# A change to a kernel

A Trainium2 kernel in raw Bass. Each change is traced through the code before it is run; then its result is given, and at the end why.

## The inputs

From the reference program:

~~~python
D_MODEL = 1024
BATCH = 1
SEQ = 256
DEPTH = 2
MIX_WIDTH = D_MODEL
GDN_HEADS = 4
GDN_HEAD_DIM = 128
GDN_WIDTH = GDN_HEADS * GDN_HEAD_DIM
GDN_CONV = 4
GDN_CHUNK = 64
NSA_HEADS = 8
NSA_KV_HEADS = 2
NSA_HEAD_DIM = 64
NSA_WIDTH = NSA_HEADS * NSA_HEAD_DIM
NSA_KV_WIDTH = NSA_KV_HEADS * NSA_HEAD_DIM
CMP_LEN = 32
CMP_STRIDE = 16
CMP_HIDDEN = 2 * NSA_HEAD_DIM
SEL_BLOCK = 64
N_SELECT = 16
WINDOW = 512
Q_BLOCK = 128
ROPE_THETA = 500000.0
ROT_DIM = NSA_HEAD_DIM // 4
D_FF = 2816
N_ADA = 9
NORM_EPS = 1e-6
IN_SIZES = (3 * GDN_WIDTH, GDN_WIDTH, GDN_HEADS, GDN_HEADS,
            NSA_WIDTH, NSA_KV_WIDTH, NSA_KV_WIDTH, NSA_KV_WIDTH,
            NSA_KV_WIDTH, NSA_KV_WIDTH, NSA_KV_WIDTH, 3 * NSA_HEADS)
IN_WIDTH = sum(IN_SIZES)
DEPTH_2 = 1
MLA_HEADS = 8
QK_NOPE = 64
QK_ROPE = 32
V_DIM = 64
Q_LORA = 384
KV_LORA = 256
ROPE_BASE = 10000.0
MLA_OUT = MLA_HEADS * V_DIM
RWKV_HEADS = 8
RWKV_HEAD = 64
RWKV_DIM = RWKV_HEADS * RWKV_HEAD
DECAY_LORA = 64
N_DIR = 2
def setup_inputs(seed=0):
    out = dict(first_inputs(seed))
    for name, value in second_inputs(seed + 1).items():
        if name != "x":
            out[name + "_2"] = value
    return out
def setup_inputs(seed=0):
    import zlib
    import numpy as np
    out = dict(_drawn_inputs(seed))
    spreads = {}
    factors = {'gdn_norm_g': 4.202,
     'cmp_pe_k': 4.237,
     'nsa_norm_g': 3.153,
     'norm_mix_g_2': 3.089,
     'q_norm_g_2': 8.0,
     'kv_norm_g_2': 4.82,
     'k_k_2': 25.93,
     'k_a_2': 2.877,
     'lnx_g_2': 43.56,
     'lnx_b_2': 58.6,
     'gate_b_2': 24.249,
     'router_expert_b_2': 51.6,
     'norm_final_g_2': 7.913,
     'norm_ffn_g_2': 8.0,
     'router_group_b_2': 8.0}
    for name, (base, spread) in spreads.items():
        noise = np.random.default_rng([zlib.crc32(name.encode()), seed]).standard_normal(out[name].shape)
        drawn = base * np.exp(spread * noise) if base else spread * noise
        out[name] = __import__('jax').numpy.asarray(drawn.astype(out[name].dtype))
    for name, factor in factors.items():
        out[name] = (out[name] * factor).astype(out[name].dtype)
    return out
~~~

## The kernel

This version passes the check below. Parts that the changes do not touch are left out, as marked.

~~~python
from contextlib import ExitStack
import numpy as np
import concourse.bass as bass
from concourse import mybir
F32 = mybir.dt.float32
I32 = mybir.dt.int32
ALU = mybir.AluOpType
ACT = mybir.ActivationFunctionType
AX_X = mybir.AxisListType.X
P = 128
D = 1024
KT = D // P
T = 256
TT = T // P
DEPTH = 2
# ... lines 16 to 40 left out
INV_SMALL, SUB = 5, 32
# ... lines 42 to 47 left out
for _l in range(DEPTH):
    for _name, _n in (("ffn0", FFN), ("mix", MIX + 8), ("mixout", 8), ("ffn1", FFN)):
        STREAM[_name, _l] = _at
        _at += _n
for _name, _n in (("mla", 6), ("rwkv_a", 4), ("uq", 3), ("ukv", 3), ("rwkv_b", 11), ("gate_a", GATES_A), ("up", 1), ("gate_b", 16 - GATES_A),
                  ("br_mla", 4), ("gu", 1), ("br_rwkv", 4), ("out", 8)):
    STREAM[_name] = _at
    _at += _n
# ... lines 56 to 69 left out
def ada_before(call):
    return sum(n for _, _, n in ADA_CALLS[1:call])
def ada_step(ffn, step):
    first = sum(ADA_CALLS[c][2] for f in range(ffn) for c in FFN_ADA[f]) + sum(ADA_STEPS[ffn][:step])
# ... lines 74 to 81 left out
    earlier = [m for m in NORMS_TO_H if m < n]
    if n in NORMS_SHIFTED and k in by_act:
        return "h_tile_act", len(by_act) * len(earlier) + by_act.index(k) + 1
    before = sum(len(BY_DVE) if m in NORMS_SHIFTED else KT for m in earlier)
# ... lines 86 to 88 left out
for _name, _n in (
    ("c", KT), ("ada_b", DEPTH * ADA), ("norm_g", DEPTH * 3 * KT), ("conv_w", DEPTH * 12 * 4),
    ("a_log", DEPTH * GDN_H), ("dt_bias", DEPTH * GDN_H), ("gdn_norm_g", DEPTH), ("nsa_norm_g", DEPTH),
    ("pe_k", DEPTH * CMP_LEN), ("pe_v", DEPTH * CMP_LEN), ("w2_k", DEPTH * P), ("w2_v", DEPTH * 64),
# ... lines 93 to 95 left out
):
    PARAMS[_name] = (_at, _n)
    _at += _n
# ... lines 99 to 101 left out
for _name, _n in (
# ... lines 103 to 106 left out
    ("inv_masks", 2 * INV_SMALL * SUB), ("ident_sub", SUB), ("wkv_masks", 2 * 3 * P),
):
    CONSTS[_name] = (_at, _n)
    _at += _n
# ... lines 111 to 113 left out
def constants():
# ... lines 115 to 152 left out
    row, col = np.arange(P)[:, None] % SUB, np.arange(SUB)[None, :]
    for direction in range(2):
        for level in range(INV_SMALL):
            b = 1 << level
            early, late = (row, col) if direction == 0 else (col, row)
# ... lines 158 to 165 left out
def pack(x):
# ... lines 167 to 170 left out
    stream = np.zeros((N_CHUNKS + DEPTH * ADA - ADA_FRONT, P, CHUNK), f)
# ... lines 172 to 179 left out
    for call, (l, at, n) in enumerate(ADA_CALLS):
# ... lines 181 to 184 left out
    for l in range(DEPTH):
# ... lines 186 to 231 left out
    two = lambda v: np.concatenate([v, v], -1)
    p = {
        "c": feat(x["c"]), "ada_b": feat(x["ada_b"]), "norm_g": feat(x["norm_g"]),
        "conv_w": x["gdn_conv_w"].reshape(DEPTH, 4, 12, P).transpose(3, 0, 2, 1),
# ... lines 236 to 256 left out
def build(nc, weights, experts_up, experts_down, params, consts, x_t, pos, out):
    ctx = ExitStack()
    sems = {}
    def S(name):
        if name not in sems:
            sems[name] = ctx.enter_context(nc.semaphore(name))
        return sems[name]
# ... lines 264 to 268 left out
    xt = sb("xt", [P, KT, T])
# ... lines 270 to 294 left out
        at, n = CONSTS[name]
# ... lines 296 to 299 left out
    def param(name, at=0, n=None):
        first, width = PARAMS[name]
# ... lines 302 to 327 left out
    def setup_act(act):
        act.dma_start(par[:, :], params).then_inc(S("tables_loaded"), 16)
        act.dma_start(cst[:, 0:N_EARLY], consts[:, 0:N_EARLY]).then_inc(S("tables_loaded"), 16)
        act.dma_start(xt[:, :, :], x_t).then_inc(S("x_loaded"), 16)
# ... lines 332 to 369 left out
    def piece_at(slot):
        if slot < 4:
            return window[:, :, slot]
        if slot < 6:
            at = (QUAD * UP_PIECES + QUAD * (slot - 4)) * CHUNK
            return arena[:, at:at + QUAD * CHUNK].rearrange("p (e n) -> p e n", e=QUAD)
        first = 4 * ((slot - 4) % 3)
        return ring[:, first:first + 4].rearrange("p e k n -> p e (k n)")
    SPLIT = 9
    def piece_part(slot, e):
        if slot < SPLIT:
            return piece_at(slot)[:, e]
# ... lines 382 to 441 left out
    def ada_sums_pe(pe, call):
        pe.wait_ge(S("ada_used"), ada_before(call + 1))
        for r, groups, b, _ in ada_rounds(call):
# ... lines 445 to 448 left out
    def ada_turn_pe(pe, call):
        pe.wait_ge(S("mod_rows"), call + 1)
        for r, groups, _, rows in ada_rounds(call):
# ... lines 452 to 465 left out
        call = max(c for c in range(1, len(ADA_CALLS)) if ada_before(c) <= q)
# ... lines 467 to 481 left out
    def mod_dve(dve, call):
        own_dve = own(dve, "dve_step")
        l, at, width = ADA_CALLS[call]
# ... lines 485 to 491 left out
        else:
            dve.wait_ge(S("ada_sums"), call + 1)
            for r, groups, _, _ in ada_rounds(call):
# ... lines 495 to 514 left out
    def square_pair(act, n, b):
        act.wait_ge(S("x_ready"), 4 * (n - 1) + b + 1)
        act.activation(sq[:, 2 * b:2 * b + 2, :], xt[:, 2 * b:2 * b + 2, :], ACT.Square).then_inc(S("sq_ready"), 1)
    def norm_tiles(n):
        return (*range(KT - 2), KT - 1, KT - 2) if n in AFTER_FFN else tuple(range(KT))
    def norm_act(act, n, shift=None, call=None):
        if n in AFTER_BACK:
            act.activation(std[:, 2:3], eps_c, ACT.Sqrt)
        for b in range(3 if n in AFTER_FFN else 0, 5):
# ... lines 524 to 532 left out
            act.activation(squares(n)[:, tiles, :], xt[:, tiles, :], ACT.Square).then_inc(S("sq_ready"), 1)
# ... lines 534 to 553 left out
    def norm_pair_act(act):
        for b in range(3, 5):
# ... lines 556 to 560 left out
            act.activation(sq[:, tiles, :], xt[:, tiles, :], ACT.Square).then_inc(S("sq_ready"), 1 if b < 4 else 6)
# ... lines 562 to 582 left out
    def norm_pair_dve(dve):
# ... lines 584 to 586 left out
        for k in range(KT):
            dve.scalar_tensor_tensor(h[:, k], xt[:, k], pair_gain[:, k:k + 1], ps[:, 5, 0:T], ALU.mult, ALU.mult).then_inc(S("h_tile_dve"), 1)
        dve.wait_ge(S("root_spread"), 8)
        wait_h(dve, 7)
        for k in range(KT):
            ins = dve.scalar_tensor_tensor(xt[:, k], xt[:, k], param("final_g")[:, k:k + 1], ps[:, 4, 0:T], ALU.mult, ALU.mult)
# ... lines 593 to 595 left out
    def warm_pe(pe, count):
        for _ in range(count):
# ... lines 598 to 608 left out
        last = pool.tensor_tensor(sq[:, 0], sq[:, 0], sq[:, 1], ALU.add)
# ... lines 610 to 636 left out
    def spread_pe(pe, n, then=4):
# ... lines 638 to 645 left out
    def norm_dve(dve, n, gain, shift=None, into=None, ada_call=None):
# ... lines 647 to 653 left out
        for k in range(KT):
# ... lines 655 to 657 left out
            ins = dve.scalar_tensor_tensor(to, xt[:, k], gain[:, k:k + 1], root, ALU.mult, ALU.mult)
# ... lines 659 to 848 left out
    def ffn_dve(dve, first, call, base, norm, gate_col):
# ... lines 850 to 852 left out
        pairs = h[:, 0:KT // 2, :].rearrange("p k (c n) -> p c k n", n=P)
        dve.tensor_tensor(h_sums[:, 0:2], in_half(h[:, :, P:T]), pairs, ALU.subtract).then_inc(S("h_sums"), 1)
# ... lines 855 to 912 left out
        def add_one(k, d):
            part = seven[d % 2][:, 2 * (k % 2):2 * (k % 2) + 2].rearrange("p a n -> p (a n)")
            return dve.scalar_tensor_tensor(xt[:, k], part, gate_col[:, k:k + 1], xt[:, k], ALU.mult, ALU.add)
# ... lines 916 to 931 left out
    inv_layer = {"xx": place(20336, 2, 2, 4, SUB), "xs": place(20848, 2, 4, 64), "xt": place(2076, 2, 4, P), "tmp": place(21360, 2, 2, 4, SUB),
                 "p1": place(21360, 2, 4, 64), "lt_sub": place(21872, 2, 4, SUB), "lt": place(9252, 2, 4, P), "lb": place(10276, 4, 4, SUB)}
    inv_lt = inv_layer["lt"]
    def inv_bufs(call):
        if call < DEPTH:
            return inv_layer
        p = call % 2
        return dict(inv_wkv, xt=xt_wkv[p], lt=lt_m0[p].rearrange("p (b m) i j -> p b m i j", b=2)[:, :, :, 0, :])
    inv_masks = const("inv_masks", 2 * INV_SMALL, SUB)
    INV_LB = 2 * INV_SMALL
    quarter = [slice(SUB * g, SUB * g + SUB) for g in range(4)]
    half_of = [slice(64 * g, 64 * g + 64) for g in range(2)]
    def inv_pairs(direction):
        return ((0, 1), (2, 3)) if direction == 0 else ((3, 2), (1, 0))
    def inv_bank_of(call, b):
        return 2 + b if call < DEPTH else b
# ... lines 948 to 951 left out
    def inv_bank(call, b, n):
        return ps[:, inv_bank_of(call, b), 4 * SUB * n:4 * SUB * (n + 1)].rearrange("p (m j) -> p m j", j=SUB)
    def inv_turned(call, level, b):
        return 2 * (INV_SMALL - 1) * call + 2 * (level - 1) + b + 1
    def inv_base(call):
        return 2 * INV_LEVELS * call, 2 * (INV_LEVELS - 1) * call
    def inv_diag_act(act, call, lt_ready, b):
        v = inv_bufs(call)
        act.wait_ge(S("lt_ready"), lt_ready - 1 + b)
        for g in range(4):
            last = act.activation(v["lt_sub"][quarter[g], b], v["lt"][quarter[g], b, :, quarter[g]], ACT.Copy)
        last.then_inc(S("diag_ready"), 1)
    def inv_diag_dve(dve, l):
        v = inv_bufs(l)
# ... lines 966 to 968 left out
        for g in range(4):
            last = dve.tensor_copy(v["lt_sub"][quarter[g], 1], v["lt"][quarter[g], 1, :, quarter[g]])
        last.then_inc(S("diag_by_dve"), 1)
    def inv_masks_pool(pool, call, direction, level):
        v = inv_bufs(call)
        base = 2 * (INV_LEVELS - 1) * call
        for b in range(2):
            if b == 1 and call < DEPTH:
                pool.wait_ge(S("diag_by_dve"), call + 1)
            else:
                pool.wait_ge(S("diag_ready"), call + 1 if call < DEPTH else 2 * call - DEPTH + b + 1)
            if level == 0 and call > 0:
                pool.wait_ge(S("xp_done"), base - 1 + b)
            if level >= 3:
                pool.wait_ge(S("p1_done"), base + 2 * (level - 3) + b + 1)
            into = v["tmp"][:, b, 1] if level == 0 else v["lb"][:, 2 * (level % 2) + b]
            pool.tensor_tensor(into, v["lt_sub"][:, b], bc(inv_masks[:, direction * INV_SMALL + level], 4), ALU.mult).then_inc(S("lb_ready"), 1)
    def inv_pool(pool, call, direction):
        own_pool = own(pool, "pool_step")
        pool.wait_ge(S("consts_loaded"), 16)
        for level in range(INV_SMALL):
            inv_masks_pool(pool, call, direction, level)
            if level == 1:
                pool.memset(inv_layer["xs"], 0.0)
                own_pool(pool.memset(inv_layer["xt"], 0.0))
    def inv_p1_pe(pe, call, direction, level, behind=None):
        v = inv_bufs(call)
        base, _ = inv_base(call)
        first, second = inv_pairs(direction)
        src, dst = half_of[direction], half_of[1 - direction]
        for b in range(2):
# ... lines 1000 to 1005 stand in the diff
                        mm = pe.matmul(inv_p1_bank(call, b)[q, SUB * m:SUB * m + SUB], v["lb"][q, 2 * (level % 2) + b, m], v["xx"][q, b, 0, m], start=True, stop=True)
                elif level == INV_SMALL:
                    for i, j in (first, second):
                        mm = pe.matmul(inv_p1_bank(call, b)[quarter[j], SUB * m:SUB * m + SUB], v["lt"][quarter[i], b, m, quarter[j]], v["xx"][quarter[i], b, 0, m],
                                       start=True, stop=True)
                else:
                    mm = pe.matmul(inv_p1_bank(call, b)[dst, 64 * m:64 * m + 64], v["lt"][src, b, m, dst], v["xs"][src, b, m], start=True, stop=True)
            mm.then_inc(S("p1_done"), 1)
            if behind is not None:
                behind(b)
    def inv_xp_pe(pe, call, direction, level, b):
        v = inv_bufs(call)
        _, base_xx = inv_base(call)
        first, second = inv_pairs(direction)
        src, dst = half_of[direction], half_of[1 - direction]
# ... lines 1021 to 1026 stand in the diff
                    mm = pe.matmul(inv_bank(call, b, 0)[q, m], v["xx"][q, b, 1, m], v["p1"][q, b, m, 0:SUB], start=True, stop=True)
        elif level == INV_SMALL:
            for m in range(4):
                q = quarter[first[1]]
                pe.matmul(inv_bank(call, b, 0)[q, m], v["xx"][q, b, 1, m], v["p1"][q, b, m, 0:SUB], start=True, stop=True)
                for i, j in (first, second):
                    mm = pe.matmul(inv_bank(call, b, 1)[quarter[i], m], v["p1"][quarter[j], b, m, 0:SUB], v["xx"][quarter[j], b, 1, m], start=True, stop=True)
        else:
            for m in range(4):
                mm = pe.matmul(inv_last_bank(call, b)[src, m], v["p1"][dst, b, m], v["xt"][dst, b, m, dst], start=True, stop=True)
        mm.then_inc(S("xp_done"), 1)
    def inv_level_act(act, call, direction, level):
        v = inv_bufs(call)
        base = 2 * (INV_LEVELS - 1) * call
        dst = half_of[1 - direction]
        for b in range(2):
            act.wait_ge(S("p1_done"), base + 2 * (level - 1) + b + 1)
            p1 = inv_p1_bank(call, b)
            if level <= INV_SMALL:
                ins = act.activation(v["p1"][:, b, :, 0:SUB], p1[:, 0:4 * SUB].rearrange("p (m j) -> p m j", j=SUB), ACT.Copy,
                                     scale=1.0 if level < INV_SMALL else -1.0)
            else:
                ins = act.activation(v["p1"][dst, b], p1[dst].rearrange("p (m j) -> p m j", j=64), ACT.Copy, scale=-1.0)
            ins.then_inc(S("p1_ready"), 1)
    def inv_level_dve(dve, call, direction, level):
        v = inv_bufs(call)
        own_dve = own(dve, "dve_step")
        base, base_xx = inv_base(call)
        first, second = inv_pairs(direction)
        src, dst = half_of[direction], half_of[1 - direction]
        wide = lambda x: x.rearrange("p n m j -> p (n m) j")
        for b in range(2):
            if level == 0:
                dve.wait_ge(S("lb_ready"), INV_LB * call + b + 1)
                flat = v["tmp"][:, b].rearrange("p n m j -> p n (m j)")
                own_dve(dve.transpose(flat[:, 0], flat[:, 1]))
                dve.tensor_tensor(wide(v["xx"][:, b]), bc(const("ident_sub"), 8), wide(v["tmp"][:, b]), ALU.subtract).then_inc(S("x_updated"), 1)
                continue
            dve.wait_ge(S("xp_done"), base_xx + 2 * (level - 1) + b + 1)
            if level < INV_SMALL:
                dve.tensor_tensor(v["xx"][:, b, 0], v["xx"][:, b, 0], inv_bank(call, b, 0), ALU.subtract).then_inc(S("x_updated"), 1)
                dve.wait_ge(S("x_updated"), base + 2 * level + b + 1)
                flat = v["xx"][:, b].rearrange("p n m j -> p n (m j)")
                dve.transpose(flat[:, 1], flat[:, 0]).then_inc(S("x_turned"), 1)
            elif level == INV_SMALL:
                (i, j), (u, w) = first, second
                at = SUB * (i % 2)
                dve.tensor_copy(v["xt"][quarter[u], b, :, quarter[w]], inv_bank(call, b, 1)[quarter[u]])
                dve.tensor_copy(v["xt"][quarter[i], b, :, quarter[j]], inv_bank(call, b, 1)[quarter[i]])
# ... lines 1076 to 1091 stand in the diff
    y_mix = place(6180, 8, T)
    dec, attn = place(11300, 2, 4, P), place(12324, 2, 4, P)
    rope_part = place(0, 4, T)
    beta_dec, decay_row = place(13348, 2, 4, P), place(14372, 4, P)
    k_tok, bv = place(14884, 4, P), place(15396, 2, 4, P)
    k_hat, q_hat = place(16420, 4, P), place(16932, 4, P)
    state, v_new, resid = place(17444, 4, P), place(17956, 2, 4, P), place(18980, 4, P)
    v_tok = place(19492, 2, TT, P)
    misc = place(20004, TT, 32)
    beta, gates = place(20068, TT, 4), place(20076, TT, 24)
    a_in, a_abs, a_exp, a_sp = (place(20124 + 8 * n, TT, 4) for n in range(4))
    log_a, neg_gc = place(20156, TT, 4), place(20164, TT, 4)
    ea, last_arg, last_dec = place(20172, 4), place(20176, 4), place(20180, 4)
    k_cmp, v_cmp = place(20192, 16), place(23728, 2, 4, 64)
    at_p, at_pt = (place(20336, 2, 512), place(1024, 2, 512)), place(21360, 2, 512)
    cmp_pt, cmp_p = place(22384, 4, P), place(22896, 16, 32)
    cmp_hid_k, cmp_hid_v = place(23408, 2, 16), place(23440, 2, 4, 32)
    cmp_max, cmp_sum = place(23696, 16), place(23712, 16)
    win_k = silu_gate[:, :, :].rearrange("p a t -> p (a t)").rearrange("p (l n) -> p l n", n=16)
    win_v = hidden[:, :, :].rearrange("p a t -> p (a t)").rearrange("p (l n) -> p l n", n=16)
    flat_k, flat_v = (v[:, :, :].rearrange("p a t -> p (a t)") for v in (silu_gate, hidden))
    cmp_pick = rstd[:, 96:128].rearrange("p (m n) -> p m n", m=2)
    cmp_hid = hid_raw[:, :, :].rearrange("p a t -> p (a t)").rearrange("p (n j) -> p n j", j=P)
    at_neg, at_sum, at_fac = (std[:, 48 * n:48 * n + 48].rearrange("p (u g r) -> p u g r", g=2, r=4) for n in range(3))
    by_head = lambda at: rstd[:, at:at + 8].rearrange("p (c h) -> p c h", c=TT)
    k_ss, k_rn2, k_root, bv_gain, q_eps = (by_head(8 * n) for n in range(5))
    o_root, o_rn, k_gain = rstd[:, 40:48], rstd[:, 80:88], rstd[:, 88:92]
    at_root, at_rn = rstd[:, 48:64], rstd[:, 64:80]
    K_SUMS, Q_SUMS = 64, 208
    SCALE = 64.0 ** -0.5
    UNITS = 6
    steps_of = {
        "nsa_by_pe": ["rot0", "rot1", "rot2", "rot3", "hid_turned", "kv", "scores0", "cmp_scores"]
                     + [s for n in range(UNITS) for s in (*((f"scores_after{n}",) if n + 1 < UNITS else ()), f"turned_a{n}", f"turned_b{n}",
                                                          *(("cmp_turned",) if n == 1 else ()), *(("sums0",) if n == 4 else ()), f"o{n}")]
                     + ["sums1", "spread"],
# ... lines 1128 to 1134 left out
        "gdn_by_pe": ["gc", "rows", "kk", "k_sums", "q_sums", "kq0", "kq1", "by_token", "v_new0", "state", "o0", "held", "v_new1", "o1",
                      "o_sums", "o_spread"],
        "gdn_by_act": ["gates", "a_exp", "softplus", "dec0", "dec1", "silu_v", "silu_k", "square_k", "silu_q", "square_q", "root",
                       "z", "v_new0", "state", "o0", "v_new1", "o1", "o_squared", "o_root"],
# ... lines 1139 to 1141 left out
    def count(by, step, l):
        if step.startswith("scores") and step != "scores0":
            step = f"scores_after{int(step[6:]) - 1}"
        if step[:5] in ("arg_a", "arg_b") and step[5:] != "0":
            step = f"{step[:5]}_after{int(step[5:]) - 1}"
# ... lines 1147 to 1154 left out
    def layer_pe(pe, l):
        by_act, by_dve = (lambda c, s: pe.wait_ge(S(f"{c}_by_act"), count(f"{c}_by_act", s, l))), \
                         (lambda c, s: pe.wait_ge(S(f"{c}_by_dve"), count(f"{c}_by_dve", s, l)))
        first = STREAM["mix", l]
# ... lines 1159 to 1291 left out
        def decays():
            by_dve("gdn", "decay")
            by_act("gdn", "gates")
# ... lines 1295 to 1339 left out
        def fresh_values(c):
# ... lines 1341 to 1343 left out
            for hd in range(GDN_H):
                mm = pe.matmul(bank(0, 4, P)[:, hd], inv_layer["xt"][:, c, hd], bv[:, 0, hd] if c == 0 else resid[:, hd], start=True, stop=True)
# ... lines 1346 to 1356 left out
        def held_state():
            by_act("gdn", "state")
            for hd in range(GDN_H):
                mm = pe.matmul(bank(1, 4, P)[:, hd], k_hat[:, hd], state[:, hd], start=True, stop=True)
            mm.then_inc(S("gdn_by_pe"), 1)
        def second_output():
            by_act("gdn", "v_new1")
            for hd in range(GDN_H):
                pe.matmul(bank(1, 4, P)[:, hd], state[:, hd], q_hat[:, hd], start=True, stop=False)
# ... lines 1366 to 1471 left out
    def layer_act(act, l):
        by_pe, by_dve = (lambda c, s: act.wait_ge(S(f"{c}_by_pe"), count(f"{c}_by_pe", s, l))), \
                        (lambda c, s: act.wait_ge(S(f"{c}_by_dve"), count(f"{c}_by_dve", s, l)))
        first = STREAM["mix", l]
# ... lines 1476 to 1499 left out
        def exponents(n):
            qt, br, heads, nk = at_unit(n)
            for g in range(2):
                by_dve("nsa", f"arg_{'ab'[g]}{n}")
                if n >= 2:
                    by_pe("nsa", f"turned_{'ab'[g]}{n - 2}")
                for i in range(len(heads)):
                    last = act.activation(at_p[n % 2][:, g, i * nk:(i + 1) * nk], ps[:, 4 + g, i * nk:(i + 1) * nk], ACT.Exp, bias=at_neg[:, n, g, i:i + 1],
                                          accum_out=at_sum[:, n, g, i:i + 1])
                last.then_inc(S("nsa_by_act"), 1)
# ... lines 1510 to 1537 left out
        act.activation(gates[:, :, :], misc[:, :, 8:32], ACT.Sigmoid).then_inc(S("gdn_by_act"), 1)
# ... lines 1539 to 1561 left out
        for level in range(1, INV_LEVELS):
# ... lines 1563 to 1592 left out
        for n in range(UNITS):
            exponents(n)
# ... lines 1595 to 1614 left out
            if n == 0:
                by_pe("gdn", "state")
                act.activation(state[:, :, :], bank(1, 4, P), ACT.Copy).then_inc(S("gdn_by_act"), 1)
# ... lines 1618 to 1648 left out
    def layer_dve(dve, l):
# ... lines 1650 to 1682 left out
        def weights(n):
            qt, br, heads, nk = at_unit(n)
            m = len(heads)
            gate = gates[:, qt, :].rearrange("p (m b) -> p m b", b=3)
# ... lines 1687 to 1783 left out
        seen = cmp_p[:, :, 0:16]
        own_dve(dve.tensor_reduce(cmp_max, seen, AX_X, ALU.max))
        own_dve(dve.tensor_scalar(cmp_max, cmp_max, -BIG / 10, None, ALU.max))
        dve.tensor_tensor(seen, seen, bc(cmp_max, 16, axis=2), ALU.subtract).then_inc(S("nsa_by_dve"), 1)
        for n in range(UNITS):
# ... lines 1789 to 1791 left out
            if n == 0:
# ... lines 1793 to 1796 left out
                own_dve(dve.tensor_tensor(cmp_sum.rearrange("p (t m) -> p t m", t=TT), cmp_sum.rearrange("p (t m) -> p t m", t=TT),
                                          gates[:, :, 0:24:3], ALU.mult))
# ... lines 1799 to 1813 left out
        by_pe("nsa", "spread")
# ... lines 1815 to 1819 left out
    def back_bank(call, j):
        return (j + 3 if call < DEPTH else j) % 4
# ... lines 1822 to 1827 left out
    def back_pe(pe, first, call, source, after=None, begun=0):
# ... lines 1829 to 1836 left out
    def back_dve(dve, first, call, gate_col=None, gain=None):
        for j in range(KT):
            dve.wait_ge(S("chunk_used"), first + j + 1)
            if gate_col is None:
                ins = dve.tensor_tensor(xt[:, j], bank(back_bank(call, j), T), xt[:, j], ALU.add)
            else:
                ins = dve.scalar_tensor_tensor(xt[:, j], bank(back_bank(call, j), T), gate_col[:, j:j + 1], xt[:, j], ALU.mult, ALU.add)
            ins.then_inc(S("back_added"), 1) if j % 2 == 0 else ins.then_inc(S("x_ready"), 1)
            if gain is not None:
# ... lines 1846 to 1849 left out
                dve.tensor_scalar(x_gain[:, j], xt[:, j], gain[:, j:j + 1], None, ALU.mult).then_inc(S("h_tile_dve"), 1)
# ... lines 1851 to 1883 left out
    def mix_pe(pe):
        by_act, by_dve = (lambda s: pe.wait_ge(S("mix_by_act"), mix_count("mix_by_act", s))), \
                         (lambda s: pe.wait_ge(S("mix_by_dve"), mix_count("mix_by_dve", s)))
        state = {"ended": False}
# ... lines 1888 to 1895 left out
        def head_tile(name, at, parts, hd):
            for k in range(parts):
# ... lines 1898 to 1902 left out
                if k < parts - 1 and (block % 8 == 7 or state["ended"]):
                    mm.then_inc(S("chunk_used"), 1)
                    state["ended"] = False
            mm.then_inc(S("mix_by_pe"), 1)
            state["ended"] = block % 8 == 7
# ... lines 1908 to 1920 left out
        def values(n):
            pair, _ = mla_unit(n)
# ... lines 1923 to 1931 left out
        first = STREAM["mla"]
# ... lines 1933 to 2021 left out
        first = STREAM["mla"]
# ... lines 2023 to 2129 left out
    inv_wkv = {"xx": place(0, 2, 2, 4, SUB), "p1": place(512, 2, 4, 64), "tmp": place(512, 2, 2, 4, SUB), "lt_sub": place(1024, 2, 4, SUB),
               "lb": place(1280, 4, 4, SUB), "xs": place(1792, 2, 4, 64)}
# ... lines 2132 to 2148 left out
    CALLS = 4
# ... lines 2150 to 2154 left out
        at = TEMPS_AT + T * (j - 6) if j < 13 else N_CONSTS + T * (j - 13)
# ... lines 2156 to 2160 left out
    def call_of(n):
        d, s = n % 2, n // 2
        return DEPTH + n, d, s, s if d == 0 else 1 - s
    def tok_of(n):
        c = call_of(n)[3]
        return slice(c * P, (c + 1) * P)
    PLACES = ("p0", "p1", "x0", "x1")
    FILL = (("p", "0", 8), ("p", "0b", 16), ("p", "1", 8), ("p", "2", 4), ("p", "3", 4), ("p", "4", 4), ("p", "5", 4),
            *((n, f"{level}{place}", 2) for n in range(CALLS) for level in range(1, INV_LEVELS) for place in ("p1", "x1")
              if level < INV_SMALL or n == 0 or n < 3 and place == "p1"))
    TILES = ((3, "5p1"), (3, "5x1"), (3, "6p1"), (3, "6x1"), ("t", "u"), ("t", "y"), ("t", "centre"), ("t", "var"))
    def steps_in(n, slot):
        at = 0
        for step, name, count in FILL:
            if (step, name) == (n, slot):
                return range(at, at + count)
            at += count
        return range(0)
    wkv_steps = {"pe": ["lora0", "v_turned", "lora1", "tok0", "bonus0", "pairs0_0", "pairs0_1", "pairs0_2", "pairs0_3", "w0", "yv0", "bonus1"],
                 "act": ["sig_w0", "sig_a0", "v_tok", "exps0", "inverse0", "sig_w1", "sig_a1", "tok0", "exps1", "inverse1", "w0", "yv0"],
                 "dve": ["zeroed", "expo0", "k_dir0", "raw0", "operands0", "bonus0", "pairs0_0", "pairs0_1", "expo1", "pairs0_2", "k_dir1",
                         "pairs0_3", "raw1", "bonus1"],
                 "pool": ["zeroed", "dir0", "rows0", "dir1", "rows1"]}
    for _n in range(CALLS):
        _next, _after, _last = _n + 1 < CALLS, _n + 2 < CALLS, _n - 1
        wkv_steps["pe"] += ([f"held{_n}"] if _n >= 2 else []) + ([f"lora{_n + 2}"] if _after else []) + ([f"u{_last}"] if _n >= 1 else []) \
            + (["tok1"] if _n == 0 else []) + ([f"y{_last}"] if _n >= 1 else []) + ([f"pairs{_n + 1}_0"] if _next else []) \
            + ([f"state{_last}"] if _n in (1, 2) else []) + ([f"pairs{_n + 1}_{i}" for i in range(1, 4)] + [f"w{_n + 1}", f"yv{_n + 1}"] if _next else []) \
            + ([f"bonus{_n + 2}"] if _after else [])
        wkv_steps["act"] += ([f"sig_w{_n + 2}", f"sig_a{_n + 2}"] if _after else []) + ([f"u{_last}"] if _n >= 1 else []) \
            + (["tok1"] if _n == 0 else []) + ([f"exps{_n + 2}", f"inverse{_n + 2}"] if _after else []) + ([f"w{_n + 1}"] if _next else []) \
# ... lines 2192 to 2198 stand in the diff
    wkv_steps["pe"] += ["bonus_spread", "u3", "y3", "centre", "var", "spread"]
    wkv_steps["act"] += ["u3", "squared", "root"]
    wkv_steps["dve"] += ["bonus_v", "y3", "rn"]
    def wkv_count(by, step):
        return wkv_steps[by].index(step) + 1
    class Done:
        def __init__(self, by):
            self.by, self.n = by, 0
        def __call__(self, ins, step):
            assert wkv_steps[self.by][self.n] == step, (self.by, step, wkv_steps[self.by][self.n])
            self.n += 1
            ins.then_inc(S(f"wkv_by_{self.by}"), 1)
    def rwkv_pe(pe):
        by_act, by_dve, by_pool = (lambda s: pe.wait_ge(S("wkv_by_act"), wkv_count("act", s))), \
                                  (lambda s: pe.wait_ge(S("wkv_by_dve"), wkv_count("dve", s))), \
                                  (lambda s: pe.wait_ge(S("wkv_by_pool"), wkv_count("pool", s)))
        done = Done("pe")
        up = STREAM["up"]
        def lora(n):
            d = n % 2
            half = half_of[d]
            if n == 0:
                pe.wait_ge(S("mix_by_act"), mix_count("mix_by_act", "y7"))
                wait_chunk(pe, up)
            elif n == 1:
                by_act("sig_a0")
            elif n == 2:
                by_act("yv0")
                by_dve("bonus1")
            else:
                by_act("yv1")
# ... lines 2230 to 2240 left out
        def fill(n, slot):
            for i in steps_in(n, slot):
# ... lines 2243 to 2254 left out
        def branch_tile(n, slot):
            if (n, slot) not in TILES:
                return
            j = TILES.index((n, slot))
# ... lines 2259 to 2275 left out
        def pairs(n, ct):
            p = n % 2
            if ct == 0:
                by_dve(f"operands{n}")
                by_pool(f"rows{n}")
                if n < 2:
                    by_act(f"tok{n}")
                elif n == 2:
                    by_act("sig_a3")
                else:
                    by_dve("bonus3")
                    by_dve("yv2")
            else:
                by_dve(f"pairs{n}_{ct - 1}")
            for i, op in enumerate((b_op[p], k_op[p])):
                for e in range(2):
                    rows = half_of[e]
                    mm = pe.matmul(bank(4 + e, 2, T)[:, i], op[rows, ct], rows_op[p][rows, ct, :, :], start=True, stop=True)
            done(mm, f"pairs{n}_{ct}")
        def first_w(n):
            c = call_of(n)[3]
            by_dve(f"pairs{n}_3")
# ... lines 2298 to 2302 left out
            else:
                by_dve(f"state{n - 2}")
# ... lines 2305 to 2307 left out
        def y_from_v(n):
            c = call_of(n)[3]
            by_dve(f"pairs{n}_3")
# ... lines 2311 to 2315 left out
        def bonus(n, b):
# ... lines 2317 to 2321 left out
            else:
                by_dve(f"pairs{n - 1}_3")
# ... lines 2324 to 2326 left out
        def held(n):
            by_dve(f"state{n - 2}")
# ... lines 2329 to 2332 left out
        def fresh(n):
            call, d, s, c = call_of(n)
# ... lines 2335 to 2344 left out
        def state(n):
            c = call_of(n)[3]
# ... lines 2347 to 2351 left out
            done(mm, f"state{n}")
        def output(n):
            call, d, s, c = call_of(n)
# ... lines 2355 to 2372 left out
        for ct in range(4):
            pairs(0, ct)
# ... lines 2375 to 2377 left out
        for n in range(CALLS):
            call, d, _, _ = call_of(n)
            more, ops = n + 1 < CALLS, n + 2 < CALLS
            for level in range(1, INV_LEVELS):
                inv_p1_pe(pe, call, d, level, behind=lambda b: fill(n, f"{level}p{b}"))
                branch_tile(n, f"{level}p1")
                if level == 1 and more:
# ... lines 2385 to 2391 left out
                if level == 4 and n in (1, 2):
                    state(n - 1)
# ... lines 2394 to 2398 left out
                if level == 1 and ops:
# ... lines 2400 to 2402 left out
                if level >= 3 and more:
                    pairs(n + 1, level - 3)
            if more:
# ... lines 2406 to 2444 left out
        done(mm, "spread")
    def rwkv_act(act):
# ... lines 2447 to 2458 left out
        def exponents(n):
            d, p = n % 2, n % 2
            by_dve(f"expo{n}")
            first, second = ((dd, -1), (sig, -1)) if d == 0 else ((sig, 1), (dd, 1))
            for i, (src, sign) in enumerate((second, first)):
                last = act.activation(rows_op[p][:, :, i, :], src, ACT.Exp, scale=sign * KAPPA)
            done(last, f"exps{n}")
            if n >= 2:
                act.activation(s_dec[:, d], s_arg[:, d], ACT.Exp, scale=-KAPPA)
            act.wait_ge(S("wkv_by_act"), wkv_count("act", f"exps{n}"))
            src, sign = (dd, 1) if d == 0 else (sig, -1)
            done(act.activation(dd, src, ACT.Exp, scale=sign * KAPPA), f"inverse{n}")
# ... lines 2471 to 2474 left out
        def gates(n, slot):
            for i in steps_in(n, slot):
                if i % KT == KT - 1:
                    j = i // KT
                    act.wait_ge(S("chunk_used"), gate_chunk(j) + 1)
                    act.activation(gate_tile(j), gate_bank(j), ACT.Sigmoid, bias=param("gate_b", j, 1)).then_inc(S("gate_evac"), 1)
# ... lines 2481 to 2486 left out
        def fresh(n):
            by_pe(f"u{n}")
            done(act.activation(w_tok[n % 2], bank(6), ACT.Copy, scale=-1.0), f"u{n}")
        def diagonal(n, b):
            inv_diag_act(act, DEPTH + n, 2 * (DEPTH + n) + 2, b)
        sigmoids(0, 0)
        sigmoids(0, 1)
        by_pe("v_turned")
        done(act.activation(v_tok2[:, :, :], ps[:, 0:2, :], ACT.Copy), "v_tok")
        gates("p", "0")
        exponents(0)
        gates("p", "0b")
        sigmoids(1, 0)
        sigmoids(1, 1)
        gates("p", "1")
        tok(0)
        gates("p", "2")
        gates("p", "3")
        exponents(1)
        diagonal(0, 0)
        gates("p", "4")
        diagonal(0, 1)
        gates("p", "5")
        first_w(0)
        y_from_v(0)
        for n in range(CALLS):
            call, d, _, _ = call_of(n)
            more, ops = n + 1 < CALLS, n + 2 < CALLS
            for level in range(1, INV_LEVELS):
                inv_level_act(act, call, d, level)
                if level <= 2 and ops:
# ... lines 2518 to 2529 stand in the diff
                first_w(n + 1)
                if n == 0:
                    y_from_v(1)
        fresh(3)
        by_pe("centre")
        done(act.activation(sq[:, 0:4, :], ps[:, 0:2, :].rearrange("p a (b t) -> p (a b) t", t=T), ACT.Square), "squared")
        by_pe("var")
        done(act.activation(ln_root, ps[:, 2, 0:16].rearrange("p (a c e) -> p a c e", c=TT, e=2), ACT.Sqrt, bias=const("lnx_eps"), scale=1.0 / 64), "root")
    def rwkv_pool(pool):
        by_act, by_dve, by_pe = (lambda s: pool.wait_ge(S("wkv_by_act"), wkv_count("act", s))), \
                                (lambda s: pool.wait_ge(S("wkv_by_dve"), wkv_count("dve", s))), \
                                (lambda s: pool.wait_ge(S("wkv_by_pe"), wkv_count("pe", s)))
        own_pool = own(pool, "pool_step")
        done = Done("pool")
        def directions(n):
            p = n % 2
            by_dve(f"k_dir{n}")
            pool.tensor_tensor(k_op[p], k_op[p], zf[:, 4:8, tok_of(n)], ALU.mult)
            done(pool.tensor_tensor(b_op[p], b_op[p], kk[:, :, tok_of(n)], ALU.mult), f"dir{n}")
        def rows(n):
            p = n % 2
# ... lines 2551 to 2556 stand in the diff
        for p in range(2):
            last = pool.memset(xt_wkv[p], 0.0)
        done(last, "zeroed")
        directions(0)
        rows(0)
        directions(1)
        rows(1)
        inv_masks_pool(pool, DEPTH, 0, 0)
        for n in range(CALLS):
            call, d, _, _ = call_of(n)
            for level in range(1, INV_SMALL):
                inv_masks_pool(pool, call, d, level)
# ... lines 2569 to 2574 stand in the diff
            if n + 1 < CALLS:
                inv_masks_pool(pool, call + 1, 1 - d, 0)
    def rwkv_dve(dve):
        own_dve = own(dve, "dve_step")
        by_pe, by_act, by_pool = (lambda s: dve.wait_ge(S("wkv_by_pe"), wkv_count("pe", s))), \
                                 (lambda s: dve.wait_ge(S("wkv_by_act"), wkv_count("act", s))), \
                                 (lambda s: dve.wait_ge(S("wkv_by_pool"), wkv_count("pool", s)))
        done = Done("dve")
        r, v = zf[:, 0:4], zf[:, 8:12]
        diagonal = [slice(64 * e, 64 * e + 64) for e in range(2)]
        def scan(n):
            by_act(f"sig_w{n}")
            if n >= 1:
                dve.wait_ge(S("wkv_by_dve"), wkv_count("dve", f"operands{n - 1}"))
            for ct in range(4):
                last = dve.tensor_tensor_scan(dd[:, ct], ones, sig[:, ct], 0.0, ALU.mult, ALU.add)
            own_dve(last)
            last = dve.tensor_scalar(half_tot[:, n], dd[:, :, P - 1], 0.5, None, ALU.mult)
            own_dve(last)
        def centred(n):
            if n >= 2:
                dve.tensor_tensor(s_arg[:, n % 2], half_tot[:, n - 2], half_tot[:, n], ALU.add)
            own_dve(dve.tensor_tensor(dd, dd, bc(half_tot[:, n], P, axis=2), ALU.subtract))
            done(dve.tensor_tensor(sig, dd, sig, ALU.subtract), f"expo{n}")
        def direction(n):
            by_act(f"sig_a{n}")
            for ct in range(4):
                last = dve.tensor_scalar(k_op[n % 2][:, ct], b_op[n % 2][:, ct], param("k_a", ct, 1), one_less_ka[:, ct:ct + 1], ALU.mult, ALU.add)
            done(last, f"k_dir{n}")
        def raw(n):
            by_pool(f"dir{n}")
            if n >= 1:
# ... lines 2607 to 2616 left out
        def bonus(n, b):
            c = call_of(n)[3]
# ... lines 2619 to 2623 left out
        def pairs(n, ct):
            d = n % 2
            masks = const("wkv_masks", 2 * 3, P)[:, 3 * d + 1:3 * d + 3, :].bitcast(I32)
            by_pe(f"pairs{n}_{ct}")
            if ct == 0:
                by_pool("zeroed" if n == 0 else f"zeroed{n}")
            for e in range(2):
                hd = 2 * ct + e
                last = dve.copy_predicated(lt_m0[d][:, hd], masks, bank(4 + e, 4, P)[:, 0:2])
                if hd % 4 == 3:
                    last.then_inc(S("lt_ready"), 1)
                last = dve.copy_predicated(m12[:, hd], masks, bank(4 + e, 4, P)[:, 2:4])
            done(last, f"pairs{n}_{ct}")
# ... lines 2637 to 2639 left out
        def state(n):
            by_pe(f"state{n}")
# ... lines 2642 to 2646 left out
            done(last, f"state{n}")
# ... lines 2648 to 2653 left out
        def branch_out(n, slot):
            if (n, slot) not in TILES:
                return
            j = TILES.index((n, slot))
# ... lines 2658 to 2668 left out
        direction(0)
# ... lines 2670 to 2672 left out
        pairs(0, 0)
        scan(1)
        pairs(0, 1)
        centred(1)
        pairs(0, 2)
        direction(1)
        pairs(0, 3)
        raw(1)
        for n in range(CALLS):
            call, d, _, _ = call_of(n)
            more, ops = n + 1 < CALLS, n + 2 < CALLS
            inv_level_dve(dve, call, d, 0)
            if n >= 2:
                add_y(n, 4, "yv")
            if more:
                bonus(n + 1, 5)
            for level in range(1, INV_LEVELS):
                inv_level_dve(dve, call, d, level)
                if level == 1:
                    if more:
                        operands(n + 1)
                    if n >= 2:
                        held(n)
                if level == 2 and ops:
                    scan(n + 2)
                if level == 3:
                    if n >= 1:
                        add_y(n - 1, 6, "y")
                    if ops:
                        centred(n + 2)
                    if more:
                        pairs(n + 1, 0)
# ... lines 2705 to 2721 stand in the diff
        by_pe("bonus_spread")
        own_dve(dve.tensor_tensor(bonus_v[:, :, :], tiles(2), v, ALU.mult))
        for ct in range(4):
            last = dve.tensor_scalar(bonus_v[:, ct], bonus_v[:, ct], param("lnx_b", ct, 1), None, ALU.add)
        done(last, "bonus_v")
        branch_out("t", "u")
        add_y(3, 6, "y")
        branch_out("t", "y")
        branch_out("t", "centre")
        by_act("root")
        done(dve.reciprocal(ln_rn, ln_root), "rn")
        branch_out("t", "var")
        by_pe("centre")
        own_dve(dve.tensor_copy(yw[:, :, :], tiles(0)))
        by_pe("spread")
        for half in range(2):
            for ct in range(2 * half, 2 * half + 2):
                last = dve.scalar_tensor_tensor(yw[:, ct], yw[:, ct], param("lnx_g", ct, 1), bank(2 + half, 2, T)[:, ct % 2], ALU.mult, ALU.mult)
            own_dve(last)
            pair = slice(2 * half, 2 * half + 2)
            own_dve(dve.tensor_tensor(yw[:, pair], yw[:, pair], bonus_v[:, pair], ALU.add))
            if half == 0:
                dve.wait_ge(S("chunk_used"), STREAM["gu"] + 1)
            dve.tensor_tensor(yw[:, pair], yw[:, pair], bank(6 + half, 2, T), ALU.mult).then_inc(S("rwkv_out"), 1)
    def merge_pe(pe):
        for j in range(KT):
            i = STREAM["br_rwkv"] + j // 2
            if j == 0:
                pe.wait_ge(S("branch_evac"), KT)
            elif j >= 2:
                pe.wait_ge(S("branch_evac"), KT + j - 1)
# ... lines 2753 to 2760 left out
        back_pe(pe, STREAM["out"], DEPTH, sq, after=route_tiles_pe(pe))
    def merge_dve(dve):
# ... lines 2763 to 2771 left out
        back_dve(dve, STREAM["out"], DEPTH, gain=param("norm_ffn_g"))
# ... lines 2773 to 2787 left out
    before, after = late(1128, QUAD * OVER, N_EXP), late(1640, QUAD * OVER)
# ... lines 2789 to 2831 left out
    def route_norm_act(act):
        act.activation(std[:, 2:3], eps_c, ACT.Sqrt)
        for b in range(5):
# ... lines 2835 to 2839 left out
            act.activation(squares(8)[:, tiles, :], xt[:, tiles, :], ACT.Square).then_inc(S("sq_ready"), 1)
# ... lines 2841 to 2924 left out
    def slots_dve(dve, n):
# ... lines 2926 to 2933 left out
        for t in range(TT):
            first, second = over_at_quad[:, q, 0, t:t + 1], over_at_quad[:, q, 1, t:t + 1]
            dve.tensor_scalar(hot_n[:, t], iota, first, None, ALU.is_equal)
            dve.tensor_scalar(w_n[:, t], iota, first, e_w[:, 0, t:t + 1], ALU.is_equal, ALU.mult)
            last = dve.tensor_scalar(slot_part[:, t], iota, second, e_w[:, 1, t:t + 1], ALU.is_equal, ALU.mult)
# ... lines 2939 to 2994 left out
        last = len(MOE_ORDER) - 1
# ... lines 2996 to 3069 left out
        last = len(MOE_ORDER) - 1
# ... lines 3071 to 3085 left out
    def moe_dve(dve):
        last = len(MOE_ORDER) - 1
# ... lines 3088 to 3104 left out
        for b in range(4):
            dve.wait_ge(S("down_bank"), 3 * 4 + b + 1)
            dve.tensor_tensor(xt[:, 2 * b:2 * b + 2, :], bank(b, 2, T), xt[:, 2 * b:2 * b + 2, :], ALU.add).then_inc(S("x_ready"), 1)
    with nc.Block() as block:
        @block.sync
        def _(sp):
            stream_sp(sp)
            for b in range(4):
                sp.wait_ge(S("x_ready"), 4 * (3 * DEPTH + 3) + b + 1)
                sp.dma_start(out[:, 2 * b:2 * b + 2], xt[:, 2 * b:2 * b + 2, :]).then_inc(S("out_stored"), 16)
            sp.wait_ge(S("out_stored"), 64)
        @block.tensor
        def _(pe):
            pe.wait_ge(S("tables_loaded"), 32)
            ada_front_pe(pe)
            for l in range(DEPTH):
# ... lines 3121 to 3133 left out
                if l + 1 < DEPTH:
# ... lines 3135 to 3145 left out
        def _(act):
            setup_act(act)
            for l in range(DEPTH):
# ... lines 3149 to 3164 left out
        def _(pool):
            for l in range(DEPTH):
# ... lines 3167 to 3171 left out
                if l + 1 < DEPTH:
# ... lines 3173 to 3176 left out
        def _(dve):
            setup_dve(dve)
            for l in range(DEPTH):
# ... lines 3180 to 3188 left out
                if l == DEPTH - 1:
# ... lines 3190 to 3197 left out
            norm_dve(dve, 9, param("norm_final_g"), into=xt)
# ... lines 3199 to 3210 left out
~~~

## The check

Each version is built for the chip and then run in the instruction-level simulator with its race detector on. The run must end, and the outputs must be finite and agree with the reference within bounds. A version can fail by a data race, a semaphore race, a deadlock, NaN or inf, wrong values, a read of memory that it has not written, or a refusal by the build. The simulator fills memory that was never written with NaN and refuses most reads of bytes that still belong to an earlier tile. The race detector takes semaphore waits and drains, with what follows from them, as order. Queue order serves between TensorE's matmuls and transposes, except in the row-tile case below; on another engine it does not order a compute instruction's write after an earlier compute instruction's read, whatever the distance. It also counts as data races, when nothing orders them, two engines on one PSUM bank and 32-partition quadrant, reads included; two matmuls from different row tiles of one tiling mode into one bank and quadrant; and two Pool instructions in which different Q7 cores both read or both write the same 16 partitions, the cores being counted from each operand's start partition. A wait on an engine's compute instruction covers its earlier compute instructions. Most reads of SBUF or PSUM bytes last written under another tensor's name are refused, padding included.

## Change 1, to the kernel above

~~~diff
--- before.py
+++ after.py
@@ -1000,6 +1000,8 @@
             if level < INV_SMALL:
                 pe.wait_ge(S("lb_ready"), INV_LB * call + 2 * level + b + 1)
             pe.wait_ge(S("x_updated"), base + 2 * (level - 1) + b + 1)
+            if level > INV_SMALL and call >= DEPTH:
+                pe.wait_ge(S("xs_spread"), call - DEPTH + 1)
             for m in range(4):
                 if level < INV_SMALL:
                     for q in quarter:
@@ -1021,6 +1023,8 @@
         pe.wait_ge(S("p1_ready"), base_xx + 2 * (level - 1) + b + 1)
         if 1 < level <= INV_SMALL:
             pe.wait_ge(S("x_turned"), inv_turned(call, level - 1, b))
+        if level > INV_SMALL and call >= DEPTH:
+            pe.wait_ge(S("xt_spread"), call - DEPTH + 1)
         if level < INV_SMALL:
             for m in range(4):
                 for q in quarter:
@@ -1076,16 +1080,12 @@
                 dve.tensor_copy(v["xs"][quarter[j], b, :, at:at + SUB], inv_bank(call, b, 0)[quarter[j]]).then_inc(S("x_updated"), 1)
             else:
                 dve.tensor_copy(v["xt"][src, b, :, dst], inv_last_bank(call, b)[src]).then_inc(S("x_updated"), 1)
-            if level == INV_SMALL - 1:
-                dve.wait_ge(S("x_turned"), inv_turned(call, level, b))
-                for g in first:
-                    at = SUB * (g % 2)
-                    dve.tensor_copy(v["xs"][quarter[g], b, :, at:at + SUB], v["xx"][quarter[g], b, 0])
-                for g in second:
-                    dve.tensor_copy(v["xt"][quarter[g], b, :, quarter[g]], v["xx"][quarter[g], b, 1])
-            if level == INV_SMALL:
-                for g in first:
-                    dve.tensor_copy(v["xt"][quarter[g], b, :, quarter[g]], v["xx"][quarter[g], b, 1])
+        if level == INV_SMALL - 1 and call < DEPTH:
+            dve.wait_ge(S("x_turned"), inv_turned(call, level, 1))
+            for g in first:
+                dve.tensor_copy(v["xs"][quarter[g], :, :, SUB * (g % 2):SUB * (g % 2) + SUB], v["xx"][quarter[g], :, 0])
+            for g in first + second:
+                dve.tensor_copy(v["xt"][quarter[g], :, :, quarter[g]], v["xx"][quarter[g], :, 1])
     conv_in = place(0, 12, T + 3)
     pz = place(3108, 12, T)
     qkv = place(6180, 12, T)
@@ -2192,7 +2192,7 @@
             + (["yv1"] if _n == 0 else [])
         wkv_steps["dve"] += ([f"operands{_n + 1}"] if _next else []) + ([f"held{_n}"] if _n >= 2 else []) \
             + ([f"y{_last}"] if _n >= 1 else []) + ([f"expo{_n + 2}"] if _after else []) + ([f"pairs{_n + 1}_0"] if _next else []) \
-            + ([f"state{_last}"] if _n in (1, 2) else []) + ([f"k_dir{_n + 2}"] if _after else []) + ([f"pairs{_n + 1}_1", f"pairs{_n + 1}_2"] if _next else []) \
+            + ([f"state{_last}"] if _n in (1, 2) else []) + ([f"pairs{_n + 1}_1", f"pairs{_n + 1}_2"] if _next else []) + ([f"k_dir{_n + 2}"] if _after else []) \
             + ([f"raw{_n + 2}"] if _after else []) + ([f"pairs{_n + 1}_3"] if _next else []) + ([f"yv{_n + 1}"] if _n in (1, 2) else []) \
             + ([f"bonus{_n + 2}"] if _after else [])
         wkv_steps["pool"] += ([f"zeroed{_n + 1}"] if _next else []) + ([f"dir{_n + 2}", f"rows{_n + 2}"] if _after else [])
@@ -2518,12 +2518,16 @@
                     sigmoids(n + 2, level - 1)
                 if level == 2 and n >= 1:
                     fresh(n - 1)
-                for slot in PLACES:
-                    gates(n, f"{level}{slot}")
+                if level == 4 and ops:
+                    exponents(n + 2)
+                if level == 5 and ops:
+                    for slot in PLACES:
+                        gates(n, f"4{slot}")
+                if not (level == 4 and ops):
+                    for slot in PLACES:
+                        gates(n, f"{level}{slot}")
                 if level == 2 and n == 0:
                     tok(1)
-                if level == 4 and ops:
-                    exponents(n + 2)
             if more:
                 diagonal(n + 1, 0)
                 diagonal(n + 1, 1)
@@ -2551,6 +2555,17 @@
             by_act(f"exps{n}")
             pool.tensor_tensor(rows_op[p][:, :, 0, :], rows_op[p][:, :, 0, :], kk[:, :, tok_of(n)], ALU.mult)
             done(pool.tensor_tensor(rows_op[p][:, :, 1, :], rows_op[p][:, :, 1, :], zf[:, 0:4, tok_of(n)], ALU.mult), f"rows{n}")
+        def spread(n):
+            call, d, _, _ = call_of(n)
+            v, (first, second) = inv_bufs(call), inv_pairs(d)
+            pool.wait_ge(S("x_turned"), inv_turned(call, INV_SMALL - 1, 1))
+            for g in first:
+                last = pool.tensor_copy(v["xs"][quarter[g], :, :, SUB * (g % 2):SUB * (g % 2) + SUB], v["xx"][quarter[g], :, 0])
+            last.then_inc(S("xs_spread"), 1)
+            for g in first + second:
+                last = pool.tensor_copy(v["xt"][quarter[g], :, :, quarter[g]], v["xx"][quarter[g], :, 1])
+            last.then_inc(S("xt_spread"), 1)
+            pool.wait_ge(S("xt_spread"), n + 1)
         pool.wait_ge(S("mix_by_act"), mix_count("mix_by_act", "y7"))
         pool.memset(inv_wkv["xs"], 0.0)
         pool.memset(lt_m0[1], 0.0)
@@ -2569,6 +2584,7 @@
                 if level == 2 and n + 1 < CALLS:
                     by_pe(f"yv{n}")
                     done(pool.memset(m12, 0.0), f"zeroed{n + 1}")
+            spread(n)
             if n + 2 < CALLS:
                 directions(n + 2)
                 rows(n + 2)
@@ -2705,17 +2721,18 @@
                 if level == 4:
                     if n in (1, 2):
                         state(n - 1)
-                    if ops:
-                        direction(n + 2)
                     if more:
                         pairs(n + 1, 1)
                 if level == 5:
                     if more:
                         pairs(n + 1, 2)
                     if ops:
+                        direction(n + 2)
+                if level == 6:
+                    if ops:
                         raw(n + 2)
-                if level == 6 and more:
-                    pairs(n + 1, 3)
+                    if more:
+                        pairs(n + 1, 3)
                 for slot in PLACES:
                     branch_out(n, f"{level}{slot}")
         tiles = lambda b: ps[:, b:b + 2, :].rearrange("p a (b t) -> p (a b) t", t=T)
~~~

### Trace

1. Hunks in order.
 - `inv_p1_pe`: PE waits `xs_spread` >= n+1 at level 6, for calls >= DEPTH.
 - `inv_xp_pe`: PE waits `xt_spread` >= n+1 at level 6, same calls.
 - `inv_level_dve`: the per-`b` copies into `xs`/`xt` go. One block after the `b` loop at level 4 remains, only for calls < DEPTH.
 - `wkv_steps["dve"]`: `k_dir` moves behind `pairs_1`, `pairs_2`.
 - ACT: `exponents(n+2)` leads at level 4; the level 4 gates move to level 5 when `ops`.
 - Pool: new `spread(n)` copies `xx` into `xs` and `xt`, with two new semaphores.
 - Pool loop: `spread(n)` runs before `directions(n+2)`.
 - DVE loop: `direction` goes to level 5, `raw` to level 6 ahead of `pairs(n+1, 3)`.

2. Layer calls: values. INV_SMALL = 5, and INV_LEVELS is 7 by the `TILES` slots 6p1 and 6x1. At level 4 the block waits `inv_turned(call, 4, 1)` = 8·call+6+1+1 = 8·call+8, the last transpose increment of the call, so both `b` are final. At level 5 `xx` is only read, so copying the `first` diagonals at level 4 instead of 5 copies the same values. Shapes: `xx[q, :, 0]` is [32,2,4,32], equal to the `xs` slice and the `xt[q, :, :, q]` slice.

3. Layer calls: order. The Pool memset of `xs` and `xt` at its level 1 ends with `own_pool`, before the level 2 `lb_ready`. DVE at level 4 follows `xp_done`, which follows that `lb_ready`, so the zeros land first. Level 6 matmuls wait `x_updated` from the level 5 copies, issued after the block, and such a wait covers earlier DVE instructions. Closed.

4. WKV: does Pool read finished `xx`? `pool.wait_ge(S("x_turned"), inv_turned(call, INV_SMALL - 1, 1))` gives 24 for call 2, 32 for call 3, 48 for call 5. All increments are from DVE in order, and `x_updated` for plane 0 was waited before each transpose. Both planes of both `b` are final.

5. Can DVE overwrite `xx` under Pool? The next writer is level 0 of call+1, behind `lb_ready` INV_LB·(call+1)+b+1. That mask product is issued by Pool after `spread(n)`, which ends in `pool.wait_ge(S("xt_spread"), n + 1)`. Ordered for n=0..2. For n=3 PE itself waits `xt_spread` >= 4 before its level 6 xp, and DVE's level 6 waits `xp_done`.

6. Pool cores. A copy starting at partition 32 gives cores 0 and 1 partitions 32–63, which full-width instructions give to cores 2 and 3. The Trainium skill's GPSIMD page says consecutive Pool instructions are no barrier between cores. Before `spread`: `x_turned` at level 4, b=1 follows PE's wait of `lb_ready` 10·call+8+1+1, Pool's last mask product, and that covers the m12 memset too. Within `spread`: quarter g starts at 32g in both copies, in input and output, so the same cores touch the same partitions. After: the `xt_spread` wait drains all six copies before full-width `directions`, `rows` or masks. Closed on both sides.

7. Readers. Level 6 p1 reads `v["xs"][src, b, m]`, with quadrants from Pool (`xs_spread`), from DVE's level 5 (`x_updated`) and one zero from the memset at the start. Direction 0: Pool writes quarter 0 columns 0:32 and quarter 1 columns 32:64; DVE writes quarter 1 columns 0:32. Direction 1, `first`=(3,2): Pool writes quarter 3 columns 32:64 and quarter 2 columns 0:32; DVE writes quarter 2 columns 32:64. The bytes are disjoint. Level 6 xp reads `xt[dst, b, m, dst]`: diagonals from Pool behind `xt_spread`, one off-diagonal block from DVE level 5 and the other zero from the memset at the start. The later u matmul is on PE, after those waits. DVE's `xt` writes at levels 5 and 6 are off-diagonal, disjoint from Pool's.

8. Earlier readers of reused buffers. `xs` is shared by all calls: PE's level 6 p1 of call n-1 precedes its level 4 xp of call n, which precedes the `x_turned` Pool waits for. `xt_wkv[p]`, reused two calls later, was read by u in the call between, also earlier on PE. Closed.

9. Steps against code. n=0: operands1, expo2, pairs1_0, then pairs1_1, pairs1_2, k_dir2, raw2, pairs1_3. The code gives level 4 `pairs(1,1)`; level 5 `pairs(1,2)`, `direction(2)`; level 6 `raw(2)`, `pairs(1,3)`. n=1 adds held at the end of the list's first group only from n=2, and state0 before pairs2_1, matching `state(n - 1)` first at level 4. n=2 has no k_dir or raw: state1, pairs3_1, pairs3_2, pairs3_3. The `Done` assert holds.

10. Is there a cycle? DVE level 6 waits PE xp 6, PE waits `xs_spread`/`xt_spread`, Pool waits only `x_turned` of level 4, after its own masks. Pool's `directions(n+2)` then needs `k_dir` at DVE level 5, which needs PE xp 5, without a spread wait. DVE's `raw` at level 6 waits `dir{n+2}`: satisfied, since Pool issues it before `rows`. `rows` needs `exps{n+2}`, which ACT issues at level 4 behind `expo{n+2}` of DVE level 3. No cycle.

11. Deferred gates. Steps before n=0 total 48, so n=0 level 4 holds 60..63 and tile 7 ends at 4x1; for n=1 it holds 84..87 and tile 10 ends at 4x1. Could PE stall on an evacuation that ACT has postponed behind `p1_done` of level 5? The next fill step after 4x1 is at 5p1, in `behind(b)`, called after `mm.then_inc(S("p1_done"), 1)` for b=1. The level 5 `p1_done` therefore arrives first and ACT reaches the gate. Tile order 7 then 8 is kept, as slots "4*" run before "5*". The waits inside `fill` are left out, but no gate step lies between. `exps` and `inverse` keep their order in `wkv_steps["act"]`, for gates are not counted there.

12. Moved `direction` and `raw`. Both are later in time; `raw{n+2}` still precedes `pairs{n+1}_3`, the value PE's `bonus(n+2)` waits for. `k_dir{n+2}` is waited by Pool explicitly. The lines of `raw` after `if n >= 1` are left out; a wait there on a PE step of an earlier iteration would be met sooner than before. DVE instructions at level 5 follow a wait on `xp_done` level 5, which covers DVE up to the level 4 `x_updated`, so dropping DVE's own `x_turned` wait leaves no read of `xx` unordered: DVE no longer reads `xx` there.

13. Legality. Pool copies SBUF to SBUF, fp32, partition starts 0/32/64/96, three free dims at most; no PSUM operand. The semaphore total cannot be formed from the printed lines, but grows by two.

14. Weighing. No fault followed from any step. The riskiest new access is the quarter-wise Pool copy from `xx`, whose core mapping differs from full-width neighbours and whose source DVE rewrites; the `x_turned` wait before it and `pool.wait_ge(S("xt_spread"), n + 1)` after it close both. What remains is the unseen body of `fill` and `raw`. The forecast is a pass.

Verdict before the run: it passes the check (chance of passing: 83 in 100).

### Result

The version passed the check. It also gave the right result on a Trainium2 chip.

## Why change 1 passed

A near version failed with a data race:

~~~text
RaceCondition: Serialization hazard (Pool instruction with Q7 core 0 reading SBUF partitions 32-47 then Pool instruction with Q7 core 2 reading SBUF partitions 32-47): the earlier instruction is Pool instruction #791 and engine Pool is only synchronized with Pool instructions through #787 when the current instruction issues; two Q7 cores both reading, or both writing, the same 16 SBUF partitions at the same time can corrupt data and hang the Pool engine (seen on trn2 hardware). Make the Pool engine wait for the earlier instruction's completion before it issues the current one.
Earlier instruction:
[cut]
~~~

From that version to this one:

~~~diff
--- before.py
+++ after.py
@@ -2566,4 +2566,5 @@
                 last = pool.tensor_copy(v["xt"][quarter[g], :, :, quarter[g]], v["xx"][quarter[g], :, 1])
             last.then_inc(S("xt_spread"), 1)
+            pool.wait_ge(S("xt_spread"), n + 1)
         pool.wait_ge(S("mix_by_act"), mix_count("mix_by_act", "y7"))
         pool.memset(inv_wkv["xs"], 0.0)
~~~

The riskiest place is `spread(n)`, which copies one 32-partition quarter at a time on Pool. The settled rule counts Q7 cores from an operand's start partition, so a copy starting at partition 32 puts core 0 on partitions 32-47. A full-width instruction puts core 2 there. The Trainium skill's GPSIMD page says consecutive Pool instructions are no barrier between cores, so queue order does not keep the two apart.

`pool.wait_ge(S("xt_spread"), n + 1)` does. The increment sits on the last of the six copies of each call, and a wait on it covers the earlier five. It stands before `directions(n + 2)` and before the next call's level 0 masks.

The near version lacks only that line. Its message names core 0, then core 2, reading 32-47, with Pool synchronized only through #787 and the earlier instruction being #791. The earlier one is thus a copy that reads quarter 1 of `xx`; the later is likely the first full-width `tensor_tensor` of `directions(n + 2)`. The message as printed names neither buffer nor call. On the entry side, the `x_turned` wait reaches Pool's last mask product through DVE, PE and `lb_ready`.

The trace in hindsight. The forecast was right, and for the real cause. Step 6 decided it: it counted cores from partition 32 and closed the exit side with the `xt_spread` wait. Step 14 named the same line. Recounted: the waits 24, 32 and 48 for calls 2, 3 and 5, the six copies, the gate steps 60..63 and 84..87, and tiles 7 and 10 all hold. Steps 11 and 12 rested partly on left-out lines of `fill` and `raw`, and step 13 left the semaphore total open; the passing run settles these for the check, and the chip run gave the right result.

To carry over. When Pool work is split into copies starting at different partitions beside full-width Pool instructions, recount which Q7 core takes each 16 partitions, reads included. Then find a completion wait on both sides of the copies.
